# A change to a kernel

A Trainium2 kernel in Tile. Each change is traced through the code before it is run; then its result is given, and at the end why.

## The inputs

From the reference program:

~~~python
D_MODEL = 1024
BATCH = 1
SEQ = 512
DEPTH = 1
CTX_LEN = 256
GRID_W = 64
A_HEADS = 4
A_DK = 128
A_DV = 128
A_KW = A_HEADS * A_DK
A_VW = A_HEADS * A_DV
A_CHUNK = 64
B_WIDTH = 512
HYENA_ORDER = 2
HYENA_SHORT = 3
HYENA_EMB = 33
HYENA_BANDS = (HYENA_EMB - 1) // 2
HYENA_FFN = 64
HYENA_FAST_DECAY = 0.3
HYENA_SLOW_DECAY = 1.5
HYENA_TARGET = 1e-2
HYENA_SHIFT = 0.05
HYENA_L1_EPS = 1e-6
D_FF = 2816
N_MOD = 9
RMS_EPS = 1e-6
COL_V = 0
COL_FFW = COL_V + A_VW
COL_FBW = COL_FFW + A_KW
COL_Q = COL_FBW + A_KW
COL_G = COL_Q + A_KW
COL_HY = COL_G + A_VW
COL_MERGE = COL_HY + 3 * B_WIDTH
IN_COLS = COL_MERGE + 2 * D_MODEL
kernel_name = 'hgrn2_hyena_macaron_dit_layer'
_drawn_inputs = setup_inputs
def setup_inputs(seed: int = 0) -> dict:
    key = jax.random.key(seed)
    ks = jax.random.split(key, 32)
    nrm = jax.random.normal
    f32 = jnp.float32
    d = D_MODEL
    return {
        'x': nrm(ks[0], (BATCH, SEQ, d), f32),
        'c': nrm(ks[1], (BATCH, d), f32),
        'ctx': nrm(ks[2], (BATCH, CTX_LEN, d), f32),
        'c_ctx': nrm(ks[3], (d,), f32),
        'mod_w': nrm(ks[4], (DEPTH, d, N_MOD * d), f32) * d ** -0.5,
        'mod_b': nrm(ks[5], (DEPTH, N_MOD * d), f32) * 0.01,
        'ffn_w_gate': nrm(ks[6], (DEPTH, 2, d, D_FF), f32) * d ** -0.5,
        'ffn_w_up': nrm(ks[7], (DEPTH, 2, d, D_FF), f32) * d ** -0.5,
        'ffn_w_down': nrm(ks[8], (DEPTH, 2, D_FF, d), f32) * D_FF ** -0.5,
        'w_in': nrm(ks[9], (DEPTH, d, IN_COLS), f32) * d ** -0.5,
        'hgrn_lb_logits': nrm(ks[10], (DEPTH + 1, 2, A_KW), f32) * 0.1,
        'hgrn_norm_w': 1.0 + 0.1 * nrm(ks[11], (DEPTH, A_DV), f32),
        'hyena_conv_w': nrm(ks[12], (DEPTH, HYENA_SHORT, 3 * B_WIDTH), f32) * HYENA_SHORT ** -0.5,
        'hyena_conv_b': nrm(ks[13], (DEPTH, 3 * B_WIDTH), f32) * 0.01,
        'hyena_w1': nrm(ks[14], (DEPTH, HYENA_EMB, HYENA_FFN), f32) * HYENA_EMB ** -0.5,
        'hyena_b1': nrm(ks[15], (DEPTH, HYENA_FFN), f32) * 0.1,
        'hyena_freq1': 1.0 + 0.1 * nrm(ks[16], (DEPTH, HYENA_FFN), f32),
        'hyena_w2': nrm(ks[17], (DEPTH, HYENA_FFN, HYENA_FFN), f32) * HYENA_FFN ** -0.5,
        'hyena_b2': nrm(ks[18], (DEPTH, HYENA_FFN), f32) * 0.1,
        'hyena_freq2': 1.0 + 0.1 * nrm(ks[19], (DEPTH, HYENA_FFN), f32),
        'hyena_w3': nrm(ks[20], (DEPTH, HYENA_FFN, HYENA_ORDER * 2 * B_WIDTH), f32) * HYENA_FFN ** -0.5,
        'hyena_bias': nrm(ks[21], (DEPTH, HYENA_ORDER, B_WIDTH), f32),
        'w_proj_a': nrm(ks[22], (DEPTH, A_VW, d), f32) * A_VW ** -0.5,
        'w_proj_b': nrm(ks[23], (DEPTH, B_WIDTH, d), f32) * B_WIDTH ** -0.5,
        'w_out': nrm(ks[24], (DEPTH, d, d), f32) * d ** -0.5,
        'final_norm_w': 1.0 + 0.1 * nrm(ks[25], (d,), f32),
    }
def setup_inputs(seed=0):
    import zlib
    import numpy as np
    out = dict(_drawn_inputs(seed))
    spreads = {}
    factors = {'ctx': 26.515,
     'c_ctx': 8.0,
     'mod_b': 3.46,
     'hgrn_lb_logits': 21.868,
     'hgrn_norm_w': 2.971,
     'hyena_conv_b': 8.0,
     'hyena_freq1': 6.401,
     'hyena_freq2': 29.19}
    for name, (base, spread) in spreads.items():
        noise = np.random.default_rng([zlib.crc32(name.encode()), seed]).standard_normal(out[name].shape)
        drawn = base * np.exp(spread * noise) if base else spread * noise
        out[name] = __import__('jax').numpy.asarray(drawn.astype(out[name].dtype))
    for name, factor in factors.items():
        out[name] = (out[name] * factor).astype(out[name].dtype)
    return out
~~~

## The kernel

This version passes the check below. Parts that the changes do not touch are left out, as marked.

~~~python
import math
from contextlib import ExitStack
import numpy as np
import concourse.bass as bass
import concourse.tile as tile
from concourse import mybir
from concourse._compat import with_exitstack
F32 = mybir.dt.float32
F32R = mybir.dt.float32r
BF16 = mybir.dt.bfloat16
U8 = mybir.dt.uint8
AF = mybir.ActivationFunctionType
ALU = mybir.AluOpType
PSUM = bass.MemoryType.PSUM
DRAM = bass.MemoryType.DRAM
P = 128
L = 512
C = 256
T = L + C
D = 1024
KT = D // P
FT = 22
NH = 4
GROUPS = ((0, 8), (8, 15), (15, 22))
EPS = 1e-6
GRID_W = 64
EMB = 33
TWO_PI_A = 6.28125
TWO_PI_B = 2.0 * math.pi - 6.28125
MAGIC = 12582912.0
PI_IN = 3.1415925
MT_FFW, MT_FBW, MT_Q, MT_G, MT_HY, MT_MA, MT_MB = 4, 8, 12, 16, 20, 32, 40
S_MODB, S_LB, S_NW, S_CW, S_CB, S_FNW = 0, 72, 88, 89, 125, 137
S_COLS = 145
class Clock:
    def __init__(self):
        self.pe = 0.0
        self.vec = 0.0
    def step(self, cost):
        pe, vec = cost
        self.pe += pe
        if vec:
            self.vec = max(self.vec, self.pe) + vec
    def fill(self, filler):
        c = next(filler, None)
        if c is None:
            return False
        self.pe += c[0]
        self.vec = max(self.vec, self.pe - c[0]) + c[1]
        return True
# ... lines 51 to 66 left out
def layer_kernel(ctx: ExitStack, tc: tile.TileContext, a: dict, out: bass.AP):
    nc = tc.nc
    V, A, G, PE = nc.vector, nc.scalar, nc.gpsimd, nc.tensor
    const = ctx.enter_context(tc.tile_pool(name="const", bufs=1))
    wp = ctx.enter_context(tc.tile_pool(name="wp", bufs=1))
    mx = ctx.enter_context(tc.tile_pool(name="mx", bufs=1))
    psp = ctx.enter_context(tc.tile_pool(name="psp", bufs=1, space=PSUM))
    dr = ctx.enter_context(tc.tile_pool(name="dr", bufs=1, space=DRAM))
    def ps(name):
        return psp.tile([P, 512], F32, tag="ps", name=name, bufs=8)
    def c8(name, dims, dt=F32):
        return mx.tile([P] + dims, dt, tag="c8", name=name, bufs=8)
    def c4(name, dims, dt=F32):
        return mx.tile([P] + dims, dt, tag="c4", name=name, bufs=8)
    def c2(name, dims, dt=F32):
        return mx.tile([P] + dims, dt, tag="c2", name=name, bufs=15)
    def c1(name, dims, dt=F32):
        return mx.tile([P] + dims, dt, tag="c1", name=name, bufs=8)
    def load(dst, src):
        nc.sync.dma_start(out=dst, in_=src)
    def store(dst, src):
        nc.sync.dma_start(out=dst, in_=src)
    def split(hi, lo, x):
        A.copy(hi, x)
        V.tensor_tensor(out=lo, in0=x, in1=hi.bitcast(F32), op=ALU.subtract)
    def raw_tile(name):
        return wp.tile([P, 1024], F32, tag="wraw", name=name, bufs=3)
    RING, ONE8, TWO4 = range(3)
    hold = lambda x, kinds: [y + (k,) for y, k in zip(x, kinds)]
    plan = []
    for g, (f0, f1) in enumerate(GROUPS):
        plan += [(a[w][0, ft], 1024) for ft in range(f0, f1) for w in ("wg", "wu")]
        down = [(a["wd"][0, dm, :, f0 * P:f1 * P], (f1 - f0) * P) for dm in range(KT)]
        plan += hold(down, [ONE8] * 3 + [RING] * 5) + down[3:6] if g == len(GROUPS) - 1 else down
    plan += [None] * 52
    plan += [(a["w_pa"][i], 1024) for i in range(4)]
    plan += hold([(a["w_out"][dm], 1024) for dm in range(KT)], [ONE8] * 2 + [TWO4] * 4 + [RING] * 2)
    for g, (f0, f1) in enumerate(GROUPS):
        gu = [(a[w][1, ft], 1024) for ft in range(f0, f1) for w in ("wg", "wu")]
# ... lines 106 to 116 left out
    def allowed(f):
        if f[0] == "z":
            return f[1] == 0 or (state["conv"] and f[1] - state["heads"] < 3)
        if f[0] == "pb":
            return ("z", 3, 1) in state["done"] and state["heads"] > 1
        return True
# ... lines 123 to 138 left out
    def prefetch(ahead=2):
        while wstate["next"] < len(plan) and len(wstate["held"]) < ahead:
            src, cols, *kind = plan[wstate["next"]] or choose()
            wstate["next"] += 1
            raw = raw_tile("wraw")
            load(raw[:, :cols], src)
            if kind == [ONE8]:
                both = c8("wkeep", [2, 1024], F32R)
                hi, lo = both[:, 0], both[:, 1]
            elif kind == [TWO4]:
                hi, lo = (c4("wkeep", [1024], F32R) for _ in range(2))
            else:
                hi = wp.tile([P, 1024], F32R, tag="whi", name="whi", bufs=3)
                lo = wp.tile([P, 1024], F32R, tag="wlo", name="wlo", bufs=3)
            split(hi[:, :cols], lo[:, :cols], raw[:, :cols])
            wstate["held"].append((hi, lo))
    def weights(ahead=2):
        prefetch(max(ahead, 1))
        return wstate["held"].pop(0)
    def mm3(outs, whi, wlo, xs, first, last):
        for o, (xhi, xlo) in zip(outs, xs):
            PE.matmul(o, whi, xhi, start=first, stop=False)
            PE.matmul(o, whi, xlo, start=False, stop=False)
        for o, (xhi, xlo) in zip(outs, xs):
            PE.matmul(o, wlo, xhi, start=False, stop=last)
    sm = const.tile([P, S_COLS], F32, name="sm")
    load(sm, a["smalls"])
    cT = const.tile([P, KT, 2], F32, name="cT")
    load(cT, a["cT"])
    cvr = mx.tile([1, 2 * D], F32, tag="c8", name="cvr", bufs=8)
    load(cvr, a["cvec"])
    pe_r = const.tile([P, 4, 8], F32, name="pe_r")
    load(pe_r, a["pos_r"])
    pe_c = c1("pe_c", [4, 64])
    load(pe_c, a["pos_c"])
    ident = const.tile([P, P], F32, name="ident")
    load(ident, a["ident"])
    ones = const.tile([P, P], F32, name="ones")
    V.memset(ones, 1.0)
    eps_t = const.tile([P, 1], F32, name="eps_t")
    V.memset(eps_t, EPS)
    m_lat = const.tile([P, 72], F32, name="m_lat")
    m_ctx = const.tile([P, 40], F32, name="m_ctx")
    h2s = const.tile([64, 516], F32, name="h2s")
    sm64 = const.tile([64, 68], F32, name="sm64")
    masks = const.tile([P, 7, P], U8, name="masks")
    nhi = const.tile([P, KT, L], F32R, name="nhi")
    nlo = const.tile([P, KT, L], F32R, name="nlo")
    h_dram = dr.tile([P, KT, L], F32, name="h_dram")
    k_dram = dr.tile([2, 2, 2, P, 4 * 256], F32, name="k_dram")
    x1_dram = dr.tile([4, P, 512], F32, name="x1_dram")
    x2_dram = dr.tile([4, P, L], F32, name="x2_dram")
    th_dram = dr.tile([16, P, L], F32, name="th_dram")
    oa_dram = dr.tile([NH, P, L], F32, name="oa_dram")
    sg_dram = dr.tile([NH, P, L], F32, name="sg_dram")
    hl = [c8("hl", [4, L]) for _ in range(2)]
    hc = c8("hc", [KT, C])
    for i in range(2):
        load(hl[i], a["xT"][:, 4 * i:4 * i + 4])
    load(hc, a["ctxT"])
    lbt = const.tile([P, 6, 8], F32, name="lbt")
    l0, l1 = sm[:, S_LB:S_LB + 8], sm[:, S_LB + 8:S_LB + 16]
    V.tensor_tensor(out=lbt[:, 0], in0=l0, in1=l1, op=ALU.max)
    V.tensor_tensor(out=lbt[:, 1], in0=l0, in1=lbt[:, 0], op=ALU.subtract)
    V.tensor_tensor(out=lbt[:, 2], in0=l1, in1=lbt[:, 0], op=ALU.subtract)
    A.activation(lbt[:, 1:3], lbt[:, 1:3], AF.Exp)
    V.tensor_tensor(out=lbt[:, 3], in0=lbt[:, 1], in1=lbt[:, 2], op=ALU.add)
    V.reciprocal(out=lbt[:, 3], in_=lbt[:, 3])
    V.tensor_tensor(out=lbt[:, 0], in0=lbt[:, 1], in1=lbt[:, 3], op=ALU.mult)
    V.tensor_scalar(out=lbt[:, 4], in0=lbt[:, 0], scalar1=-0.5, scalar2=0.5, op0=ALU.mult, op1=ALU.add)
    V.tensor_scalar(out=lbt[:, 5], in0=lbt[:, 0], scalar1=0.5, scalar2=0.5, op0=ALU.mult, op1=ALU.add)
    lb_c1, lb_c0 = lbt[:, 4], lbt[:, 5]
    lb_n1 = const.tile([P, 8], F32, name="lb_n1")
    V.tensor_scalar_mul(out=lb_n1, in0=lb_c1, scalar1=-1.0)
    A.activation(cT, cT, AF.Silu)
    cvb = c8("cvb", [2, D])
    for i in range(4):
        p_ = ps("ps_cv")
        PE.matmul(p_, ones[0:1, :], cvr[:, i * 512:i * 512 + 512], start=True, stop=True)
        A.activation(cvb[:, i // 2, (i % 2) * 512:(i % 2) * 512 + 512], p_, AF.Silu)
    junk = c8("junk", [2048])
    def mod_tile(j, dm, both, alloc=None):
        raw = alloc("wmod", [1024]) if alloc else raw_tile("wmod")
        load(raw, a["mod_w"][j * 8 + dm])
        col = j * 8 + dm
        for i, m in enumerate((m_lat, m_ctx) if both else (m_lat,)):
            V.scalar_tensor_tensor(out=junk[:, 0:1024], in0=raw, scalar=1.0, in1=cvb[:, i], op0=ALU.mult, op1=ALU.mult,
                                   accum_out=m[:, col:col + 1])
    def mod_fin(j, both):
        cs = slice(j * 8, j * 8 + 8)
        for m in (m_lat, m_ctx) if both else (m_lat,):
            V.tensor_tensor(out=m[:, cs], in0=m[:, cs], in1=sm[:, S_MODB + j * 8:S_MODB + j * 8 + 8], op=ALU.add)
            if j in (1, 4, 7):
                V.tensor_scalar_add(out=m[:, cs], in0=m[:, cs], scalar1=1.0)
            if j in (2, 5, 8):
                V.tensor_scalar_mul(out=m[:, cs], in0=m[:, cs], scalar1=0.5)
    def mod_steps():
        for j in range(2, 9):
            for dm in range(8):
                mod_tile(j, dm, j < 5)
                if dm == 7:
                    mod_fin(j, j < 5)
                yield
    def hk(hs, kt):
        return hs[kt // 4][:, kt % 4] if isinstance(hs, list) else hs[:, kt]
    def sq_add(acc, x, kt, alloc, n, eng=None):
        if kt == 0:
            A.activation(acc, x, AF.Square)
            return
        t = alloc("sq", [n])
        A.activation(t, x, AF.Square)
        if eng is G:
            G.tensor_tensor(out=acc, in0=acc, in1=t, op=ALU.add)
        else:
            V.tensor_tensor(out=acc, in0=acc, in1=t, op=ALU.add)
    def rstd_steps(acc, n, name, res):
        k = n // P
        p_ = ps("ps_sum")
        for c in range(k):
            PE.matmul(p_[:, c:c + 1], acc[:, c * P:c * P + P], ones[:, 0:1], start=True, stop=True)
        rr = const.tile([P, 4], F32, tag="rr", name="rr", bufs=2)
        A.activation(rr[:, 0:k], p_[:, 0:k], AF.Sqrt, bias=eps_t, scale=1.0 / D)
        V.reciprocal(out=rr[:, 0:k], in_=rr[:, 0:k])
        dg = c2("dg", [4, P])
        for c in range(k):
            V.tensor_scalar_mul(out=dg[:, c], in0=ident, scalar1=rr[:, c:c + 1])
        yield
        pr = ps("ps_rb")
        for c in range(k):
            PE.matmul(pr[:, c * P:c * P + P], ones, dg[:, c], start=True, stop=True)
        r = (c2 if n > 256 else c1)(name, [n])
        A.copy(r, pr[:, 0:n])
        res.append(r)
        yield
    def modulate(hs, r, s, ohi, olo, m, js, jm, alloc, on_pool=False):
        n = s.stop - s.start
        for kt in range(KT):
            cs = m[:, jm * 8 + kt:jm * 8 + kt + 1]
            ch = m[:, js * 8 + kt:js * 8 + kt + 1]
            t = alloc("mt", [n])
            if on_pool:
                G.tensor_tensor(out=t, in0=hk(hs, kt)[:, s], in1=r, op=ALU.mult)
                A.activation(t, t, AF.Identity, bias=ch, scale=cs)
                A.copy(ohi[:, kt, s], t)
                G.tensor_tensor(out=olo[:, kt, s], in0=t, in1=ohi[:, kt, s].bitcast(F32), op=ALU.subtract)
            else:
                V.scalar_tensor_tensor(out=t, in0=hk(hs, kt)[:, s], scalar=cs, in1=r, op0=ALU.mult, op1=ALU.mult)
                A.activation(ohi[:, kt, s], t, AF.Identity, bias=ch)
                V.scalar_tensor_tensor(out=olo[:, kt, s], in0=t, scalar=ch, in1=ohi[:, kt, s].bitcast(F32),
                                       op0=ALU.add, op1=ALU.subtract)
            yield
    def norm_steps(acc, hs, s, ohi, olo, m, js, jm, alloc, on_pool=False):
        res = []
        yield from rstd_steps(acc, s.stop - s.start, "r", res)
        yield from modulate(hs, res[0], s, ohi, olo, m, js, jm, alloc, on_pool)
    def adv(gen, n=1):
        for _ in range(n):
            next(gen, None)
    LS, CS_ = slice(0, L), slice(0, C)
    def gate_up(ws, xs, pss):
        whi, wlo = ws
        for kt in range(KT):
            ks = slice(kt * P, kt * P + P)
            mm3(pss, whi[:, ks], wlo[:, ks], [(hi[:, kt, s], lo[:, kt, s]) for hi, lo, s in xs], kt == 0, kt == KT - 1)
    def hidden(pg, pu, n, alloc, alloc2):
        sg = alloc("sg", [n])
        md = alloc("md", [n])
        mid = alloc2("mid", [2, n], F32R)
        A.activation(sg, pg, AF.Silu)
        V.tensor_tensor(out=md, in0=pu, in1=sg, op=ALU.mult)
        split(mid[:, 0], mid[:, 1], md)
        return mid
    def down(ws, mids, outs):
        whi, wlo = ws
        nf = len(mids)
        for i in range(nf):
            ks = slice(i * P, i * P + P)
            mm3(outs, whi[:, ks], wlo[:, ks], mids[i], i == 0, i == nf - 1)
    def residual(hs, dm, s, p_, m, jg):
        x = hk(hs, dm)[:, s]
        V.scalar_tensor_tensor(out=x, in0=p_, scalar=m[:, jg * 8 + dm:jg * 8 + dm + 1], in1=x, op0=ALU.mult, op1=ALU.add)
    chi = c8("chi", [KT, C], F32R)
    clo = c8("clo", [KT, C], F32R)
    acc = c2("acc", [L])
    accc = c1("accc", [C])
    for kt in range(KT):
        v3 = hk(hl, kt).rearrange("p (r w) -> p r w", w=GRID_W)
        if kt < 4:
            e = pe_r[:, kt, :].unsqueeze(2).broadcast_to([P, 8, GRID_W])
        else:
            e = pe_c[:, kt - 4, :].unsqueeze(1).broadcast_to([P, 8, GRID_W])
        V.tensor_tensor(out=v3, in0=v3, in1=e, op=ALU.add)
        sq_add(acc, hk(hl, kt), kt, c2, L, G)
    for kt in range(KT):
        sq_add(accc, hc[:, kt], kt, c1, C, G)
    rl, rx = [], []
    stats = [rstd_steps(acc, L, "r", rl), rstd_steps(accc, C, "rc", rx)]
    pm1 = [ps("ps_m1") for _ in range(2)]
    for i in range(8):
        mod_tile(0, i, True, c4)
        raw = c4("wmod1", [1024])
        load(raw, a["mod_w1"][i])
        for q in range(2):
            PE.matmul(pm1[q][0:2, :], cT[:, i], raw[:, q * 512:q * 512 + 512], start=i == 0, stop=i == 7)
        if i >= 6:
            adv(stats[0])
            adv(stats[1])
    mrow = mx.tile([2, D], F32, tag="c8", name="mrow", bufs=8)
    for q in range(2):
        A.copy(mrow[:, q * 512:q * 512 + 512], pm1[q][0:2, :])
    prefetch()
    p_ = ps("ps_mt")
    for dm in range(8):
        PE.matmul(p_[:, 2 * dm:2 * dm + 2], mrow[:, dm * P:dm * P + P], ident[0:2, 0:2], start=True, stop=True)
    pv = p_[:, 0:16].rearrange("p (d i) -> p d i", i=2)
    V.tensor_copy(m_lat[:, 8:16], pv[:, :, 0])
    V.tensor_copy(m_ctx[:, 8:16], pv[:, :, 1])
    mod_fin(1, True)
    mod_fin(0, True)
    g1 = modulate(hl, rl[0], LS, nhi, nlo, m_lat, 0, 1, c2)
    g2 = modulate(hc, rx[0], CS_, chi, clo, m_ctx, 0, 1, c1, True)
    for _ in range(KT):
        adv(g1)
        adv(g2)
    def filter_net():
        mf = raw_tile("mf")
        load(mf[:, 0:896], a["masks"])
        V.tensor_copy(masks.rearrange("p l s -> p (l s)"), mf[:, 0:896])
        load(sm64, a["smalls64"])
        zw = raw_tile("zw")
        load(zw[0:EMB, 0:512], a["zT"])
        load(zw[0:EMB, 512:576], a["hy_w1"])
        yield
        def sine_layer(dst, p_, b, fr):
            u, kk = junk[0:64, 1024:1536], junk[0:64, 1536:2048]
            V.tensor_scalar(out=u, in0=p_[:64, :], scalar1=b, scalar2=fr, op0=ALU.add, op1=ALU.mult)
            V.tensor_scalar(out=kk, in0=u, scalar1=1.0 / (2.0 * math.pi), scalar2=MAGIC, op0=ALU.mult, op1=ALU.add)
            V.tensor_scalar_sub(out=kk, in0=kk, scalar1=MAGIC)
            V.scalar_tensor_tensor(out=u, in0=kk, scalar=-TWO_PI_A, in1=u, op0=ALU.mult, op1=ALU.add)
            V.scalar_tensor_tensor(out=u, in0=kk, scalar=-TWO_PI_B, in1=u, op0=ALU.mult, op1=ALU.add)
            V.tensor_scalar(out=u, in0=u, scalar1=PI_IN, scalar2=-PI_IN, op0=ALU.min, op1=ALU.max)
            A.activation(dst, u, AF.Sin)
        p1 = ps("ps_f1")
        PE.matmul(p1[:64, :], zw[0:EMB, 512:576], zw[0:EMB, 0:512], start=True, stop=True)
        h1 = raw_tile("h1")[0:64, 0:512]
        sine_layer(h1, p1, sm64[:, 64:65], sm64[:, 65:66])
        yield
        p2 = ps("ps_f2")
        PE.matmul(p2[:64, :], sm64[:, 0:64], h1, start=True, stop=True)
        V.memset(h2s[:, 0:1], 0.0)
        sine_layer(h2s[:, 1:513], p2, sm64[:, 66:67], sm64[:, 67:68])
        yield
    def background():
        mods = mod_steps()
        for _ in filter_net():
            yield
            adv(mods)
            yield
            adv(mods)
            yield
        yield from mods
    bg = background()
    lat_x, ctx_x = (nhi, nlo, LS), (chi, clo, CS_)
    for gi, (f0, f1) in enumerate(GROUPS):
        ml, mc = [], []
        for ft in range(f0, f1):
            pss = []
            for _ in range(2):
                pl, pc = ps("ps_gl"), ps("ps_gc")
                gate_up(weights(), [lat_x, ctx_x], [pl, pc[:, 0:C]])
                pss.append((pl, pc[:, 0:C]))
            ml.append(hidden(pss[0][0], pss[1][0], L, c2, c4))
            mc.append(hidden(pss[0][1], pss[1][1], C, c1, c2))
            adv(bg, 1 if ft < 3 else 3)
        lx = [[(x[:, 0], x[:, 1])] for x in ml]
        cx = [[(x[:, 0], x[:, 1])] for x in mc]
        if gi < len(GROUPS) - 1:
            for dm in range(KT):
                pl, pc = ps("ps_dl"), ps("ps_dc")
                down(weights(), [x + y for x, y in zip(lx, cx)], [pl, pc[:, 0:C]])
                residual(hl, dm, LS, pl, m_lat, 2)
                residual(hc, dm, CS_, pc[:, 0:C], m_ctx, 2)
            continue
        for _ in bg:
            pass
        acc = c2("acc", [L])
        kept = []
        for dm in range(KT):
            pl = ps("ps_dl")
            kept.append(weights(min(2, KT - dm)))
            down(kept[dm], lx, [pl])
            residual(hl, dm, LS, pl, m_lat, 2)
            sq_add(acc, hk(hl, dm), dm, c2, L)
            store(h_dram[:, dm], hk(hl, dm))
        accc = c1("accc", [C])
        nl = norm_steps(acc, hl, LS, nhi, nlo, m_lat, 3, 4, c2)
        for n, dm in enumerate((6, 7, 0, 1, 2, 3, 4, 5)):
            pc = ps("ps_dc")
            prefetch(1 if n == 0 else 2)
            down(weights() if n >= 5 else kept[dm], cx, [pc[:, 0:C]])
            if n >= 1:
                adv(nl, 1 if n < 3 else 2)
# ... lines 441 to 443 left out
    deferred = []
    def flush(all_=False):
        for d in list(deferred):
            d[0] -= 1
            if d[0] <= 0 or all_:
                deferred.remove(d)
                d[1]()
    PU = 8 * 3 * 0.2158
# ... lines 452 to 460 left out
                vts["ps"] = [ps("ps_v") for _ in range(6)]
# ... lines 462 to 494 left out
        xs = [lat_x, ctx_x] if kind == "z" and f[2] < 2 else [lat_x]
        pss = [ps("ps_w")] + [ps("ps_wc")[:, 0:C] for _ in xs[1:]]
        whi, wlo = weights()
        cost = PU / 2 if len(xs) == 1 else PU * 0.77
        for kt in range(KT):
# ... lines 500 to 503 left out
        pc = pss[0]
# ... lines 505 to 560 left out
    def fill_all():
        for _ in range(52):
            prefetch()
            f = chosen.pop(0)
            for c in fill_tile(f):
                yield c
                flush()
            state["done"].add(f)
        flush(True)
    fill = fill_all()
    ck = Clock()
    def need(f):
        while f not in state["done"]:
            ck.fill(fill)
        flush(True)
# ... lines 576 to 578 left out
    def context_norm():
        yield 0.0, 8.0
        for _ in norm_steps(accc, hc, CS_, chi, clo, m_ctx, 3, 4, c1):
            yield 0.2, 1.2
    fhi = c8("fhi", [4, 2, 256], F32R)
    flo = c8("flo", [4, 2, 256], F32R)
    for i in range(4):
        raw = raw_tile("traw")
        load(raw[:, 0:512], a["dft"][i].rearrange("p j f -> p (j f)"))
        split(fhi[:, i].rearrange("p j f -> p (j f)"), flo[:, i].rearrange("p j f -> p (j f)"), raw[:, 0:512])
    def ftab(par, cs, j, f):
        s = slice(f * P, f * P + P)
        return fhi[:, par * 2 + cs, j, s], flo[:, par * 2 + cs, j, s]
    def filters():
        def operands(hh, o):
            cs = slice(hh * 256, hh * 256 + 256)
            w3 = mx.tile([64, 2, 256], F32, tag="c2", name="w3", bufs=15)
            load(w3, a["hy_w3"][:, 2 * o:2 * o + 2, cs])
            hyb = c1("hyb", [256])
            load(hyb, a["hy_bias"][o, cs].partition_broadcast(P))
            wl = mx.tile([1, 256], F32, tag="c1", name="wl", bufs=8)
            load(wl, a["win_last"][:, cs])
            return w3, hyb, wl
        def window(hh, q4):
            win = c2("win", [2, 256])
            load(win, a["win"][hh, q4])
            return win
# ... lines 606 to 609 left out
        for u, (hh, o) in enumerate(units):
# ... lines 611 to 646 left out
                la = mx.tile([1, 256], F32, tag="c1", name="la", bufs=8)
# ... lines 648 to 682 left out
    for i in range(2):
        raw = raw_tile("traw")
        load(raw[:, 0:512], a["dft"][4 + i].rearrange("p j f -> p (j f)"))
        split(ihi[:, i].rearrange("p j f -> p (j f)"), ilo[:, i].rearrange("p j f -> p (j f)"), raw[:, 0:512])
    def itab(par, cs, j, s):
        if par == 0:
            return ihi[:, cs, j, s], ilo[:, cs, j, s]
        return fhi[:, 2 + cs, j, s], flo[:, 2 + cs, j, s]
# ... lines 691 to 769 left out
    def view(tl, off, dims):
        return bass.AP(tensor=tl.tensor, offset=tl.offset + off, ap=[tl.ap[0]] + [list(d) for d in dims])
    oa = {}
    def head(hd):
        hs = slice(hd * P, hd * P + P)
        F, KR, q_ = (heads[hd][k] for k in ("F", "KR", "q"))
        vt = lambda c: vts["v"][c // 2][:, c % 2, hs]
        QA = c4("QA", [2, L])
# ... lines 778 to 780 left out
        V.tensor_tensor(out=kd, in0=KR[:, 0, 0:L], in1=KR[:, 1, 0:L], op=ALU.add)
        yield 0.0, 2.0
        sc = c2("sc", [4, P])
        p_ = ps("ps_s")
# ... lines 785 to 787 left out
        V.tensor_tensor(out=sc, in0=p_.rearrange("p (c t) -> p c t", c=4),
                        in1=ident.unsqueeze(1).broadcast_to([P, 4, P]), op=ALU.mult)
        tcur, nb = F, T
        def merged(lv):
            b = 1 << lv
            km = c2("km", [L])
            A.copy(km.rearrange("p (j h i) -> p j h i", h=2, i=b),
                   view(KR, 0, ([2 * b, L // (2 * b)], [T + b, 2], [1, b])))
            return km
# ... lines 797 to 839 left out
        S = [St[:, 0], St[:, 1]]
        p_ = ps("ps_s0")
# ... lines 842 to 862 left out
        ssq = const.tile([P, 4], F32, tag="ssq", name="ssq", bufs=2)
# ... lines 864 to 866 left out
        A.activation(ssq, ssq, AF.Sqrt, bias=eps_t, scale=1.0 / P)
        V.reciprocal(out=ssq, in_=ssq)
# ... lines 869 to 877 left out
        V.scalar_tensor_tensor(out=g_, in0=pt, scalar=sm[:, S_NW:S_NW + 1], in1=g_, op0=ALU.mult, op1=ALU.mult)
# ... lines 879 to 894 left out
    for _ in fill:
        pass
    ysp = [[c8("ysp", [4, L], F32R) for _ in range(2)] for _ in range(2)]
    for i in range(4):
        whi, wlo = weights()
        for k2 in range(2):
# ... lines 901 to 909 left out
            split(ysp[0][dm // 4][:, dm % 4], ysp[1][dm // 4][:, dm % 4], th)
    hn = [c8("hn", [4, L]) for _ in range(2)]
    HS = (slice(0, 256), slice(256, 512))
    accs, kept = [], []
    for half, s in enumerate(HS):
        ac = c1("ach", [256])
        accs.append(ac)
        n0 = norm_steps(accs[0], hn, HS[0], nhi, nlo, m_lat, 6, 7, c1)
        for n, dm in enumerate(range(KT) if half == 0 else (6, 7, 0, 1, 2, 3, 4, 5)):
            if half == 0:
                kept.append(weights(min(2, KT - dm)))
            elif n >= 4:
                prefetch(2 if n < 6 else 4)
# ... lines 923 to 936 left out
    early, kept = [], []
    adv(n0, 8)
    n1 = norm_steps(accs[1], hn, HS[1], nhi, nlo, m_lat, 6, 7, c1)
    for i in range(4):
        early.append(ps("ps_e1"))
        kept.append(weights(4 - i))
        gate_up(kept[i], [(nhi, nlo, HS[0])], [early[i][:, HS[0]]])
        adv(n1, 1 if i < 2 else 8)
    for kt in range(KT):
        ks = slice(kt * P, kt * P + P)
        for i in range(4):
            mm3([early[i][:, HS[1]]], kept[i][0][:, ks], kept[i][1][:, ks], [(nhi[:, kt, HS[1]], nlo[:, kt, HS[1]])],
                kt == 0, kt == KT - 1)
    for gi, (f0, f1) in enumerate(GROUPS):
        ml = []
        for ft in range(f0, f1):
            if ft < 2:
                pss = early[2 * ft:2 * ft + 2]
            else:
                pss = []
                for _ in range(2):
                    pl = ps("ps_gl")
# ... lines 959 to 968 left out
        accs, kept = [], []
        def finish(half):
            s = HS[half]
            r = []
            yield from rstd_steps(accs[half], 256, "r", r)
            for dm in range(KT):
                t = c1("fo", [256])
                V.scalar_tensor_tensor(out=t, in0=hk(hn, dm)[:, s], scalar=sm[:, S_FNW + dm:S_FNW + dm + 1], in1=r[0],
                                       op0=ALU.mult, op1=ALU.mult)
                load(out[dm, :, s], t)
                yield
        for half, s in enumerate(HS):
            ac = c1("ach", [256])
            accs.append(ac)
            hx = [[(x[:, 0, s], x[:, 1, s])] for x in ml]
            fin = finish(0)
            for n, dm in enumerate(range(KT) if half == 0 else (6, 7, 0, 1, 2, 3, 4, 5)):
                pl = ps("ps_dl")
                if half == 0:
# ... lines 988 to 994 left out
        for _ in finish(1):
# ... lines 996 to 1022 left out
    ac = np.arange(GRID_W, dtype=f32)[:, None] * omega
# ... lines 1024 to 1027 left out
    masks = np.stack([(x >> l) == 1 for l in range(7)], axis=1).astype(f32)
# ... lines 1029 to 1033 left out
def _arrays(i):
    i = {k: np.asarray(v) for k, v in i.items()}
    def fmaj(w):
        n = w.shape[-1] // 128
        return w.reshape(-1, 128, n, 128).transpose(2, 1, 0, 3).reshape(n, 128, -1)
# ... lines 1039 to 1047 left out
    smalls64 = np.concatenate([
        i["hyena_w2"][0], i["hyena_b1"][0][:, None], i["hyena_freq1"][0][:, None],
        i["hyena_b2"][0][:, None], i["hyena_freq2"][0][:, None]], axis=1)
    d = {
        "xT": i["x"][0].T.reshape(8, 128, 512).transpose(1, 0, 2),
        "ctxT": i["ctx"][0].T.reshape(8, 128, 256).transpose(1, 0, 2),
        "cvec": np.stack([i["c"][0], i["c_ctx"]]).reshape(1, 2048),
        "cT": np.stack([i["c"][0], i["c_ctx"]]).reshape(2, 8, 128).transpose(2, 1, 0),
        "mod_w1": i["mod_w"][0][:, 1024:2048].reshape(8, 128, 1024),
        "smalls": smalls, "smalls64": smalls64,
        "mod_w": i["mod_w"][0].T.reshape(72, 128, 1024),
        "wg": np.stack([fmaj(w) for w in i["ffn_w_gate"][0]]),
        "wu": np.stack([fmaj(w) for w in i["ffn_w_up"][0]]),
        "wd": np.stack([fmaj(w) for w in i["ffn_w_down"][0]]),
        "w_in": fmaj(w_in),
# ... lines 1063 to 1072 left out
def _build(arrays):
    import concourse.bacc as bacc
    nc = bacc.Bacc("TRN2", target_bir_lowering=False, num_devices=1)
    aps = {k: nc.dram_tensor(f"in_{k}", v.shape, mybir.dt.from_np(v.dtype), kind="ExternalInput").ap()
           for k, v in arrays.items()}
    out = nc.dram_tensor("out_T", (8, 128, 512), F32, kind="ExternalOutput").ap()
    with tile.TileContext(nc, schedule_with_timeline_sim=True) as tc:
        layer_kernel(tc, aps, out)
    return nc
def kernel(**inputs):
    from concourse.bass_utils import run_bass_kernel_spmd
    arrays = _arrays(inputs)
    nc = _build(arrays)
    r = run_bass_kernel_spmd(nc, [{f"in_{k}": v for k, v in arrays.items()}], core_ids=[0])
    o = np.asarray(r.results[0]["out_T"]).reshape(1024, 512)
    return np.ascontiguousarray(o.T)[None]
~~~

## The check

Each version is built for the chip and then run in the instruction-level simulator with its race detector on. The run must end, and the outputs must be finite and agree with the reference within bounds. A version can fail by a data race, a semaphore race, a deadlock, NaN or inf, wrong values, a read of memory that it has not written, or a refusal by the build. The simulator fills memory that was never written with NaN and refuses most reads of bytes that still belong to an earlier tile. Tile gives a tile its slot at its first write; tiles of one tag take their slots in the order in which the code first writes them, while other ready work may be reordered; a deadlock over slots is found when the kernel is built. The race detector takes semaphore waits and drains, with what follows from them, as order. Queue order serves between TensorE's matmuls and transposes, except in the row-tile case below; on another engine it does not order a compute instruction's write after an earlier compute instruction's read, whatever the distance. It also counts as data races, when nothing orders them, two engines on one PSUM bank and 32-partition quadrant, reads included; two matmuls from different row tiles of one tiling mode into one bank and quadrant; and two Pool instructions in which different Q7 cores both read or both write the same 16 partitions, the cores being counted from each operand's start partition. A wait on an engine's compute instruction covers its earlier compute instructions. Most reads of SBUF or PSUM bytes last written under another tensor's name are refused, padding included.

## Change 1, to the kernel above

~~~diff
--- before.py
+++ after.py
@@ -95,7 +95,8 @@
     hold = lambda x, kinds: [y + (k,) for y, k in zip(x, kinds)]
     plan = []
     for g, (f0, f1) in enumerate(GROUPS):
-        plan += [(a[w][0, ft], 1024) for ft in range(f0, f1) for w in ("wg", "wu")]
+        gu = [(a[w][0, ft], 1024) for ft in range(f0, f1) for w in ("wg", "wu")]
+        plan += hold(gu[:4], [RING] * 3 + [TWO4]) + gu[4:] if g == 0 else gu
         down = [(a["wd"][0, dm, :, f0 * P:f1 * P], (f1 - f0) * P) for dm in range(KT)]
         plan += hold(down, [ONE8] * 3 + [RING] * 5) + down[3:6] if g == len(GROUPS) - 1 else down
     plan += [None] * 52
@@ -165,9 +166,7 @@
     load(sm, a["smalls"])
     cT = const.tile([P, KT, 2], F32, name="cT")
     load(cT, a["cT"])
-    cvr = mx.tile([1, 2 * D], F32, tag="c8", name="cvr", bufs=8)
-    load(cvr, a["cvec"])
-    pe_r = const.tile([P, 4, 8], F32, name="pe_r")
+    pe_r = c1("pe_r", [4, 8])
     load(pe_r, a["pos_r"])
     pe_c = c1("pe_c", [4, 64])
     load(pe_c, a["pos_c"])
@@ -195,73 +194,78 @@
     hc = c8("hc", [KT, C])
     for i in range(2):
         load(hl[i], a["xT"][:, 4 * i:4 * i + 4])
-    load(hc, a["ctxT"])
+    cvb = c8("cvb", [2, D])
+    load(cvb, a["cvec"].partition_broadcast(P))
+    A.activation(cT, cT, AF.Silu)
+    A.activation(cvb, cvb, AF.Silu)
     lbt = const.tile([P, 6, 8], F32, name="lbt")
-    l0, l1 = sm[:, S_LB:S_LB + 8], sm[:, S_LB + 8:S_LB + 16]
-    V.tensor_tensor(out=lbt[:, 0], in0=l0, in1=l1, op=ALU.max)
-    V.tensor_tensor(out=lbt[:, 1], in0=l0, in1=lbt[:, 0], op=ALU.subtract)
-    V.tensor_tensor(out=lbt[:, 2], in0=l1, in1=lbt[:, 0], op=ALU.subtract)
-    A.activation(lbt[:, 1:3], lbt[:, 1:3], AF.Exp)
-    V.tensor_tensor(out=lbt[:, 3], in0=lbt[:, 1], in1=lbt[:, 2], op=ALU.add)
-    V.reciprocal(out=lbt[:, 3], in_=lbt[:, 3])
-    V.tensor_tensor(out=lbt[:, 0], in0=lbt[:, 1], in1=lbt[:, 3], op=ALU.mult)
-    V.tensor_scalar(out=lbt[:, 4], in0=lbt[:, 0], scalar1=-0.5, scalar2=0.5, op0=ALU.mult, op1=ALU.add)
-    V.tensor_scalar(out=lbt[:, 5], in0=lbt[:, 0], scalar1=0.5, scalar2=0.5, op0=ALU.mult, op1=ALU.add)
     lb_c1, lb_c0 = lbt[:, 4], lbt[:, 5]
     lb_n1 = const.tile([P, 8], F32, name="lb_n1")
-    V.tensor_scalar_mul(out=lb_n1, in0=lb_c1, scalar1=-1.0)
-    A.activation(cT, cT, AF.Silu)
-    cvb = c8("cvb", [2, D])
-    for i in range(4):
-        p_ = ps("ps_cv")
-        PE.matmul(p_, ones[0:1, :], cvr[:, i * 512:i * 512 + 512], start=True, stop=True)
-        A.activation(cvb[:, i // 2, (i % 2) * 512:(i % 2) * 512 + 512], p_, AF.Silu)
+    def recurrence_bounds():
+        l0, l1 = sm[:, S_LB:S_LB + 8], sm[:, S_LB + 8:S_LB + 16]
+        V.tensor_tensor(out=lbt[:, 0], in0=l0, in1=l1, op=ALU.max)
+        V.tensor_tensor(out=lbt[:, 1], in0=l0, in1=lbt[:, 0], op=ALU.subtract)
+        V.tensor_tensor(out=lbt[:, 2], in0=l1, in1=lbt[:, 0], op=ALU.subtract)
+        A.activation(lbt[:, 1:3], lbt[:, 1:3], AF.Exp)
+        V.tensor_tensor(out=lbt[:, 3], in0=lbt[:, 1], in1=lbt[:, 2], op=ALU.add)
+        V.reciprocal(out=lbt[:, 3], in_=lbt[:, 3])
+        V.tensor_tensor(out=lbt[:, 0], in0=lbt[:, 1], in1=lbt[:, 3], op=ALU.mult)
+        V.tensor_scalar(out=lbt[:, 4], in0=lbt[:, 0], scalar1=-0.5, scalar2=0.5, op0=ALU.mult, op1=ALU.add)
+        V.tensor_scalar(out=lbt[:, 5], in0=lbt[:, 0], scalar1=0.5, scalar2=0.5, op0=ALU.mult, op1=ALU.add)
+        V.tensor_scalar_mul(out=lb_n1, in0=lb_c1, scalar1=-1.0)
     junk = c8("junk", [2048])
-    def mod_tile(j, dm, both, alloc=None):
-        raw = alloc("wmod", [1024]) if alloc else raw_tile("wmod")
-        load(raw, a["mod_w"][j * 8 + dm])
-        col = j * 8 + dm
-        for i, m in enumerate((m_lat, m_ctx) if both else (m_lat,)):
-            V.scalar_tensor_tensor(out=junk[:, 0:1024], in0=raw, scalar=1.0, in1=cvb[:, i], op0=ALU.mult, op1=ALU.mult,
-                                   accum_out=m[:, col:col + 1])
-    def mod_fin(j, both):
-        cs = slice(j * 8, j * 8 + 8)
-        for m in (m_lat, m_ctx) if both else (m_lat,):
-            V.tensor_tensor(out=m[:, cs], in0=m[:, cs], in1=sm[:, S_MODB + j * 8:S_MODB + j * 8 + 8], op=ALU.add)
-            if j in (1, 4, 7):
-                V.tensor_scalar_add(out=m[:, cs], in0=m[:, cs], scalar1=1.0)
-            if j in (2, 5, 8):
-                V.tensor_scalar_mul(out=m[:, cs], in0=m[:, cs], scalar1=0.5)
+    def dot(raw, i, res):
+        return V.scalar_tensor_tensor(out=junk[:, 0:1024], in0=raw, scalar=1.0, in1=cvb[:, i], op0=ALU.mult, op1=ALU.mult,
+                               accum_out=res)
     def mod_steps():
         for j in range(2, 9):
-            for dm in range(8):
-                mod_tile(j, dm, j < 5)
-                if dm == 7:
-                    mod_fin(j, j < 5)
+            ms = (m_lat, m_ctx) if j < 5 else (m_lat,)
+            for dm in range(0, KT, 2):
+                raw = c8("wmod", [2, 1024])
+                nc.gpsimd.dma_start(out=raw, in_=a["mod_w"][j * 8 + dm:j * 8 + dm + 2].rearrange("n p k -> p n k"))
                 yield
+                for k in range(2):
+                    for i, m in enumerate(ms):
+                        col = j * 8 + dm + k
+                        tc.keep_in_program_order(dot(raw[:, k], i, m[:, col:col + 1]))
+                if dm == KT - 2:
+                    cs = slice(j * 8, j * 8 + 8)
+                    for m in ms:
+                        V.tensor_tensor(out=m[:, cs], in0=m[:, cs], in1=sm[:, S_MODB + j * 8:S_MODB + j * 8 + 8],
+                                        op=ALU.add)
+                        if j in (4, 7):
+                            V.tensor_scalar_add(out=m[:, cs], in0=m[:, cs], scalar1=1.0)
+                        if j in (2, 5, 8):
+                            V.tensor_scalar_mul(out=m[:, cs], in0=m[:, cs], scalar1=0.5)
+    LS, CS_ = slice(0, L), slice(0, C)
     def hk(hs, kt):
         return hs[kt // 4][:, kt % 4] if isinstance(hs, list) else hs[:, kt]
-    def sq_add(acc, x, kt, alloc, n, eng=None):
-        if kt == 0:
-            A.activation(acc, x, AF.Square)
+    def sq_add(acc, x, n, alloc, cols):
+        if n == 0:
+            acc.append(alloc("acc", [cols]))
+            A.activation(acc[0], x, AF.Square)
             return
-        t = alloc("sq", [n])
+        t = alloc("sq", [cols])
         A.activation(t, x, AF.Square)
-        if eng is G:
-            G.tensor_tensor(out=acc, in0=acc, in1=t, op=ALU.add)
+        if n == KT - 1:
+            acc.append(t)
         else:
-            V.tensor_tensor(out=acc, in0=acc, in1=t, op=ALU.add)
+            V.tensor_tensor(out=acc[0], in0=acc[0], in1=t, op=ALU.add)
     def rstd_steps(acc, n, name, res):
         k = n // P
         p_ = ps("ps_sum")
         for c in range(k):
-            PE.matmul(p_[:, c:c + 1], acc[:, c * P:c * P + P], ones[:, 0:1], start=True, stop=True)
+            for i, x in enumerate(acc):
+                PE.matmul(p_[:, c:c + 1], x[:, c * P:c * P + P], ones[:, 0:1], start=i == 0, stop=i == len(acc) - 1)
+        yield from rstd_of(p_, k, name, res)
+    def rstd_of(p_, k, name, res):
+        n = k * P
         rr = const.tile([P, 4], F32, tag="rr", name="rr", bufs=2)
         A.activation(rr[:, 0:k], p_[:, 0:k], AF.Sqrt, bias=eps_t, scale=1.0 / D)
         V.reciprocal(out=rr[:, 0:k], in_=rr[:, 0:k])
         dg = c2("dg", [4, P])
-        for c in range(k):
-            V.tensor_scalar_mul(out=dg[:, c], in0=ident, scalar1=rr[:, c:c + 1])
+        V.tensor_tensor(out=dg[:, 0:k], in0=ident.unsqueeze(1).broadcast_to([P, k, P]),
+                        in1=rr[:, 0:k].unsqueeze(2).broadcast_to([P, k, P]), op=ALU.mult)
         yield
         pr = ps("ps_rb")
         for c in range(k):
@@ -270,34 +274,31 @@
         A.copy(r, pr[:, 0:n])
         res.append(r)
         yield
-    def modulate(hs, r, s, ohi, olo, m, js, jm, alloc, on_pool=False):
-        n = s.stop - s.start
-        for kt in range(KT):
-            cs = m[:, jm * 8 + kt:jm * 8 + kt + 1]
-            ch = m[:, js * 8 + kt:js * 8 + kt + 1]
-            t = alloc("mt", [n])
-            if on_pool:
-                G.tensor_tensor(out=t, in0=hk(hs, kt)[:, s], in1=r, op=ALU.mult)
-                A.activation(t, t, AF.Identity, bias=ch, scale=cs)
-                A.copy(ohi[:, kt, s], t)
-                G.tensor_tensor(out=olo[:, kt, s], in0=t, in1=ohi[:, kt, s].bitcast(F32), op=ALU.subtract)
-            else:
-                V.scalar_tensor_tensor(out=t, in0=hk(hs, kt)[:, s], scalar=cs, in1=r, op0=ALU.mult, op1=ALU.mult)
-                A.activation(ohi[:, kt, s], t, AF.Identity, bias=ch)
-                V.scalar_tensor_tensor(out=olo[:, kt, s], in0=t, scalar=ch, in1=ohi[:, kt, s].bitcast(F32),
-                                       op0=ALU.add, op1=ALU.subtract)
-            yield
-    def norm_steps(acc, hs, s, ohi, olo, m, js, jm, alloc, on_pool=False):
+    def modulate(kt, hs, r, s, ohi, olo, ch, cs, alloc, on_pool=False):
+        t = alloc("mt", [s.stop - s.start])
+        if on_pool:
+            G.tensor_tensor(out=t, in0=hk(hs, kt)[:, s], in1=r, op=ALU.mult)
+            A.activation(t, t, AF.Identity, bias=ch, scale=cs)
+            A.copy(ohi[:, kt, s], t)
+            G.tensor_tensor(out=olo[:, kt, s], in0=t, in1=ohi[:, kt, s].bitcast(F32), op=ALU.subtract)
+        else:
+            V.scalar_tensor_tensor(out=t, in0=hk(hs, kt)[:, s], scalar=cs, in1=r, op0=ALU.mult, op1=ALU.mult)
+            A.activation(ohi[:, kt, s], t, AF.Identity, bias=ch)
+            V.scalar_tensor_tensor(out=olo[:, kt, s], in0=t, scalar=ch, in1=ohi[:, kt, s].bitcast(F32),
+                                   op0=ALU.add, op1=ALU.subtract)
+    def norm_steps(acc, hs, s, ohi, olo, m, js, jm, alloc):
         res = []
         yield from rstd_steps(acc, s.stop - s.start, "r", res)
-        yield from modulate(hs, res[0], s, ohi, olo, m, js, jm, alloc, on_pool)
+        for kt in range(KT):
+            ch, cs = (m[:, j * 8 + kt:j * 8 + kt + 1] for j in (js, jm))
+            modulate(kt, hs, res[0], s, ohi, olo, ch, cs, alloc)
+            yield
     def adv(gen, n=1):
         for _ in range(n):
             next(gen, None)
-    LS, CS_ = slice(0, L), slice(0, C)
-    def gate_up(ws, xs, pss):
+    def gate_up(ws, xs, pss, kts=range(KT)):
         whi, wlo = ws
-        for kt in range(KT):
+        for kt in kts:
             ks = slice(kt * P, kt * P + P)
             mm3(pss, whi[:, ks], wlo[:, ks], [(hi[:, kt, s], lo[:, kt, s]) for hi, lo, s in xs], kt == 0, kt == KT - 1)
     def hidden(pg, pu, n, alloc, alloc2):
@@ -319,53 +320,65 @@
         V.scalar_tensor_tensor(out=x, in0=p_, scalar=m[:, jg * 8 + dm:jg * 8 + dm + 1], in1=x, op0=ALU.mult, op1=ALU.add)
     chi = c8("chi", [KT, C], F32R)
     clo = c8("clo", [KT, C], F32R)
-    acc = c2("acc", [L])
-    accc = c1("accc", [C])
-    for kt in range(KT):
-        v3 = hk(hl, kt).rearrange("p (r w) -> p r w", w=GRID_W)
-        if kt < 4:
-            e = pe_r[:, kt, :].unsqueeze(2).broadcast_to([P, 8, GRID_W])
-        else:
-            e = pe_c[:, kt - 4, :].unsqueeze(1).broadcast_to([P, 8, GRID_W])
-        V.tensor_tensor(out=v3, in0=v3, in1=e, op=ALU.add)
-        sq_add(acc, hk(hl, kt), kt, c2, L, G)
-    for kt in range(KT):
-        sq_add(accc, hc[:, kt], kt, c1, C, G)
+    def moved(kt):
+        w0, w1 = c4("wm0", [1024]), c4("wm1", [1024])
+        load(w0, a["mod_w"][kt])
+        load(w1, a["mod_w1"][kt])
+        return w0, w1
+    mods = [moved(0)]
+    prefetch(2)
+    mods.append(moved(1))
+    prefetch(4)
+    mods.append(moved(2))
+    pick = c1("pick", [4, 4])
+    V.memset(pick, 0.0)
+    for c in range(4):
+        V.memset(pick[:, c, c:c + 1], 1.0)
     rl, rx = [], []
-    stats = [rstd_steps(acc, L, "r", rl), rstd_steps(accc, C, "rc", rx)]
-    pm1 = [ps("ps_m1") for _ in range(2)]
-    for i in range(8):
-        mod_tile(0, i, True, c4)
-        raw = c4("wmod1", [1024])
-        load(raw, a["mod_w1"][i])
-        for q in range(2):
-            PE.matmul(pm1[q][0:2, :], cT[:, i], raw[:, q * 512:q * 512 + 512], start=i == 0, stop=i == 7)
-        if i >= 6:
-            adv(stats[0])
-            adv(stats[1])
-    mrow = mx.tile([2, D], F32, tag="c8", name="mrow", bufs=8)
-    for q in range(2):
-        A.copy(mrow[:, q * 512:q * 512 + 512], pm1[q][0:2, :])
-    prefetch()
-    p_ = ps("ps_mt")
-    for dm in range(8):
-        PE.matmul(p_[:, 2 * dm:2 * dm + 2], mrow[:, dm * P:dm * P + P], ident[0:2, 0:2], start=True, stop=True)
-    pv = p_[:, 0:16].rearrange("p (d i) -> p d i", i=2)
-    V.tensor_copy(m_lat[:, 8:16], pv[:, :, 0])
-    V.tensor_copy(m_ctx[:, 8:16], pv[:, :, 1])
-    mod_fin(1, True)
-    mod_fin(0, True)
-    g1 = modulate(hl, rl[0], LS, nhi, nlo, m_lat, 0, 1, c2)
-    g2 = modulate(hc, rx[0], CS_, chi, clo, m_ctx, 0, 1, c1, True)
-    for _ in range(KT):
-        adv(g1)
-        adv(g2)
+    def first_sums(x, n, alloc, pos, p_):
+        for kt in range(KT):
+            if pos:
+                v3 = hk(x, kt).rearrange("p (r w) -> p r w", w=GRID_W)
+                if kt < 4:
+                    e = pe_r[:, kt, :].unsqueeze(2).broadcast_to([P, 8, GRID_W])
+                else:
+                    e = pe_c[:, kt - 4, :].unsqueeze(1).broadcast_to([P, 8, GRID_W])
+                V.tensor_tensor(out=v3, in0=v3, in1=e, op=ALU.add)
+            t = alloc("sq", [n])
+            A.activation(t, hk(x, kt), AF.Square)
+            for c in range(n // P):
+                PE.matmul(p_[:, 0:4], t[:, c * P:c * P + P], pick[:, c], start=kt == 0 and c == 0,
+                          stop=kt == KT - 1 and c == n // P - 1)
+    pl, pc = ps("ps_sum"), ps("ps_sum")
+    first_sums(hl, L, c2, True, pl)
+    for _ in rstd_of(pl, 4, "r", rl):
+        pass
+    first_sums(hc, C, c1, False, pc)
+    for _ in rstd_of(pc, 2, "rc", rx):
+        pass
+    m01 = const.tile([P, KT, 2, 2], F32, name="m01")
+    def first_norm(kt):
+        w0, w1 = mods.pop(0)
+        p_ = ps("ps_m1")
+        for i in range(KT):
+            PE.matmul(p_[:, 0:2], w1[:, i * P:i * P + P], cT[:, i], start=i == 0, stop=i == KT - 1)
+        for i in range(2):
+            dot(w0, i, m01[:, kt, 0, i:i + 1])
+        b0, b1 = (sm[:, S_MODB + 8 * j + kt:S_MODB + 8 * j + kt + 1] for j in range(2))
+        V.tensor_scalar_add(out=m01[:, kt, 0], in0=m01[:, kt, 0], scalar1=b0)
+        V.tensor_scalar(out=m01[:, kt, 1], in0=p_[:, 0:2], scalar1=b1, scalar2=1.0, op0=ALU.add, op1=ALU.add)
+        if kt + 3 < KT:
+            mods.append(moved(kt + 3))
+        modulate(kt, hl, rl[0], LS, nhi, nlo, m01[:, kt, 0, 0:1], m01[:, kt, 1, 0:1], c2)
+        modulate(kt, hc, rx[0], CS_, chi, clo, m01[:, kt, 0, 1:2], m01[:, kt, 1, 1:2], c1, True)
     def filter_net():
-        mf = raw_tile("mf")
-        load(mf[:, 0:896], a["masks"])
-        V.tensor_copy(masks.rearrange("p l s -> p (l s)"), mf[:, 0:896])
+        mf = c8("mf", [896])
+        load(mf, a["masks"])
         load(sm64, a["smalls64"])
-        zw = raw_tile("zw")
+        yield
+        V.tensor_copy(masks.rearrange("p l s -> p (l s)"), mf)
+        yield
+        zw = c8("zw", [2048])
         load(zw[0:EMB, 0:512], a["zT"])
         load(zw[0:EMB, 512:576], a["hy_w1"])
         yield
@@ -380,7 +393,7 @@
             A.activation(dst, u, AF.Sin)
         p1 = ps("ps_f1")
         PE.matmul(p1[:64, :], zw[0:EMB, 512:576], zw[0:EMB, 0:512], start=True, stop=True)
-        h1 = raw_tile("h1")[0:64, 0:512]
+        h1 = zw[0:64, 1024:1536]
         sine_layer(h1, p1, sm64[:, 64:65], sm64[:, 65:66])
         yield
         p2 = ps("ps_f2")
@@ -390,26 +403,43 @@
         yield
     def background():
         mods = mod_steps()
-        for _ in filter_net():
-            yield
+        for _ in range(5):
             adv(mods)
             yield
-            adv(mods)
-            yield
+        yield from filter_net()
         yield from mods
     bg = background()
     lat_x, ctx_x = (nhi, nlo, LS), (chi, clo, CS_)
     for gi, (f0, f1) in enumerate(GROUPS):
         ml, mc = [], []
+        first = []
+        if gi == 0:
+            kept = [weights(4 - i) for i in range(4)]
+            first_norm(0)
+            pl, pc = [ps("ps_gl") for _ in range(4)], [ps("ps_gc")[:, 0:C] for _ in range(2)]
+            for kt in range(KT):
+                if kt + 1 < KT:
+                    first_norm(kt + 1)
+                for i in range(4):
+                    gate_up(kept[i], [lat_x, ctx_x] if i < 2 else [lat_x], [pl[i], pc[i]] if i < 2 else [pl[i]], (kt,))
+            prefetch(2)
+            recurrence_bounds()
+            for i in range(2, 4):
+                pc.append(ps("ps_gc")[:, 0:C])
+                gate_up(kept[i], [ctx_x], [pc[i]])
+            first = list(zip(pl, pc))
         for ft in range(f0, f1):
             pss = []
             for _ in range(2):
+                if first:
+                    pss.append(first.pop(0))
+                    continue
                 pl, pc = ps("ps_gl"), ps("ps_gc")
                 gate_up(weights(), [lat_x, ctx_x], [pl, pc[:, 0:C]])
                 pss.append((pl, pc[:, 0:C]))
+                adv(bg)
             ml.append(hidden(pss[0][0], pss[1][0], L, c2, c4))
             mc.append(hidden(pss[0][1], pss[1][1], C, c1, c2))
-            adv(bg, 1 if ft < 3 else 3)
         lx = [[(x[:, 0], x[:, 1])] for x in ml]
         cx = [[(x[:, 0], x[:, 1])] for x in mc]
         if gi < len(GROUPS) - 1:
@@ -418,10 +448,11 @@
                 down(weights(), [x + y for x, y in zip(lx, cx)], [pl, pc[:, 0:C]])
                 residual(hl, dm, LS, pl, m_lat, 2)
                 residual(hc, dm, CS_, pc[:, 0:C], m_ctx, 2)
+                adv(bg)
             continue
         for _ in bg:
             pass
-        acc = c2("acc", [L])
+        acc = []
         kept = []
         for dm in range(KT):
             pl = ps("ps_dl")
@@ -430,7 +461,7 @@
             residual(hl, dm, LS, pl, m_lat, 2)
             sq_add(acc, hk(hl, dm), dm, c2, L)
             store(h_dram[:, dm], hk(hl, dm))
-        accc = c1("accc", [C])
+        accc = []
         nl = norm_steps(acc, hl, LS, nhi, nlo, m_lat, 3, 4, c2)
         for n, dm in enumerate((6, 7, 0, 1, 2, 3, 4, 5)):
             pc = ps("ps_dc")
@@ -912,7 +943,7 @@
     HS = (slice(0, 256), slice(256, 512))
     accs, kept = [], []
     for half, s in enumerate(HS):
-        ac = c1("ach", [256])
+        ac = []
         accs.append(ac)
         n0 = norm_steps(accs[0], hn, HS[0], nhi, nlo, m_lat, 6, 7, c1)
         for n, dm in enumerate(range(KT) if half == 0 else (6, 7, 0, 1, 2, 3, 4, 5)):
@@ -943,10 +974,8 @@
         gate_up(kept[i], [(nhi, nlo, HS[0])], [early[i][:, HS[0]]])
         adv(n1, 1 if i < 2 else 8)
     for kt in range(KT):
-        ks = slice(kt * P, kt * P + P)
         for i in range(4):
-            mm3([early[i][:, HS[1]]], kept[i][0][:, ks], kept[i][1][:, ks], [(nhi[:, kt, HS[1]], nlo[:, kt, HS[1]])],
-                kt == 0, kt == KT - 1)
+            gate_up(kept[i], [(nhi, nlo, HS[1])], [early[i][:, HS[1]]], (kt,))
     for gi, (f0, f1) in enumerate(GROUPS):
         ml = []
         for ft in range(f0, f1):
@@ -975,10 +1004,10 @@
                 t = c1("fo", [256])
                 V.scalar_tensor_tensor(out=t, in0=hk(hn, dm)[:, s], scalar=sm[:, S_FNW + dm:S_FNW + dm + 1], in1=r[0],
                                        op0=ALU.mult, op1=ALU.mult)
-                load(out[dm, :, s], t)
+                store(out[dm, :, s], t)
                 yield
         for half, s in enumerate(HS):
-            ac = c1("ach", [256])
+            ac = []
             accs.append(ac)
             hx = [[(x[:, 0, s], x[:, 1, s])] for x in ml]
             fin = finish(0)
@@ -1051,9 +1080,9 @@
     d = {
         "xT": i["x"][0].T.reshape(8, 128, 512).transpose(1, 0, 2),
         "ctxT": i["ctx"][0].T.reshape(8, 128, 256).transpose(1, 0, 2),
-        "cvec": np.stack([i["c"][0], i["c_ctx"]]).reshape(1, 2048),
+        "cvec": np.stack([i["c"][0], i["c_ctx"]]),
         "cT": np.stack([i["c"][0], i["c_ctx"]]).reshape(2, 8, 128).transpose(2, 1, 0),
-        "mod_w1": i["mod_w"][0][:, 1024:2048].reshape(8, 128, 1024),
+        "mod_w1": fmaj(i["mod_w"][0][:, 1024:2048]),
         "smalls": smalls, "smalls64": smalls64,
         "mod_w": i["mod_w"][0].T.reshape(72, 128, 1024),
         "wg": np.stack([fmaj(w) for w in i["ffn_w_gate"][0]]),
~~~

### Trace

1. Hunks in order.
 - The plan tags the first four gate/up weights RING×3, TWO4.
 - `cvr` goes; `pe_r` moves to tag c1; `cvb` is a broadcast DMA into c8.
 - The lower-bound arithmetic moves into `recurrence_bounds()`.
 - `mod_tile`/`mod_fin` become `dot` and a new `mod_steps`, with `wmod` in c8, a Pool-queue DMA and `tc.keep_in_program_order`.
 - `sq_add` fills a list; `rstd_of` is split out; `dg` is one broadcast multiply.
 - `modulate` handles one kt; `gate_up` takes `kts`.
 - `moved`, `pick`, `first_sums`, `m01` and `first_norm` replace the opening.
 - `mf` and `zw` move from wraw to c8; `h1` sits inside `zw`.
 - `background` takes five `mods` steps, then the filter net, then the rest.
 - Group 0 interleaves its first four matrices; `adv(bg)` moves.
 - `acc`, `accc`, `ac` become lists; `cvec` and `mod_w1` change layout.

2. Layouts. `fmaj` of the [1024,1024] slice gives [8,128,1024], so `w1[:, i*P:i*P+P]` is contraction tile i for output tile kt. With `cT[:, i]` of [128,2], the sum over i = 0..7 is output tile kt for both conditions. `m01[:, kt, 1]` adds b1 and 1.0, as `mod_fin(1)` did; shift column 0 adds b0. `cvec` [2,1024] broadcast over partitions fills `cvb` [128,2,1024] whole. The values agree.

3. Does `first_sums` lose a column through the start flag? It writes `p_[:, 0:4]` each time, with start only at kt=0, c=0. `pick[:, c]` is one in column c and zero elsewhere, so the c=0 matmul overwrites all four columns and later ones add. Latent ends at kt=7, c=3; context uses c=0..1 and reads columns 0:2. In `rstd_steps`, each column finishes its two-term group before the next start clears bits; the Trainium skill's PSUM page says that start clears bits, not data. Correct.

4. PSUM tag, eight slots. At kt=0 the held tiles become pl[0..3] and pc[0..1], six banks. The `ps_m1` tiles rotate over the other two, each freed by `V.tensor_scalar(out=m01[:, kt, 1], in0=p_[:, 0:2]...`. After kt=7, pc[2] and pc[3] bring the total to eight; the ft=0 hidden calls free four before ft=2 asks. One tile per bank keeps the interleaved groups apart.

5. Weight ring and c4. `prefetch(4)` has written whi/wlo three times and `wkeep` twice in c4. Calls weights(4), (3), (2), (1) pop without fetching. `prefetch(2)` after the kt loop reuses the slots of kept[0] and kept[1], both finished there; kept[2]'s slot is wanted only at the second matrix of ft=2, after its context pass. c4 holds three pairs from `moved` plus two for `wkeep`: exactly eight. `moved(3)` waits on the matmuls and dots of first_norm(0), written earlier. The later eight `mid` tiles find all slots released. No cycle.

6. List sums. `sq_add` appends at n=0 and n=7; generators run lazily, after the fill, in the printed calls. The half-loop calls are left out, but they needed index 0 first under the old form too. `context_norm` now holds two c1 tiles; later c1 use is partly left out.

7. First reads. Columns 0:16 of m_lat and m_ctx are no longer written. Printed later norms use js,jm of 3,4 and 6,7, and residual uses 2, so no printed read meets them. `h1` overwrites zw[0:64, 1024:1536] before the p2 matmul reads it. `lbt` is written in group 0, before any recurrence.

8. c8, eight slots of 8 KiB. Live through group 0: hl ×2, hc, cvb, junk, chi, clo. That is seven, and hl, hc, chi, clo, cvb and junk all have later uses. One slot remains. Calls of `adv(bg)`:
 - 1: wmod(2,0) takes the slot.
 - 2: its dots, then wmod(2,2).
 - 3 and 4: wmod(2,4), then wmod(2,6).
 - 5: dots of (2,6), finish of j=2, and then, before the yield, wmod(3,0) is loaded. Its dots lie after that yield.
 - 6: `filter_net` begins with `mf = c8(...)` and `load(mf, a["masks"])`.

9. Who frees a slot for mf? Only wmod(3,0) can. Its reads are the dots emitted when `yield from mods` resumes, at call 11 (five filter yields fill calls 6 to 10). So mf's first write needs dots that stand later in the code than mf's reader, `V.tensor_copy(masks..., mf)`, and later than zw's loads, matmul and sine layer.

10. Can those dots be moved ahead? Ordinary ready work may be, and their inputs (raw, cvb) are ready; junk[:, 0:1024] is disjoint from the sine columns 1024:2048. But each is wrapped: `tc.keep_in_program_order(dot(...))`. Read by its name, the dot stays behind earlier Vector instructions, among them the masks copy. Then the dot waits on the copy, the copy on the mf load, the load on the slot, and the slot on the dot. If the wrapper ordered only wrapped instructions among themselves, the dots could pass the copy and the cycle would open; its definition is not shown.

11. Is j=2 ready for residual, and do ONE8 tiles fit? j=2 ends at call 5, before group 0's down pass. The background has 33 yields, so call 34 ends it, at the end of group 1's gate pass (12+8+14). ONE8 tiles come in group 2, after cvb and junk are released. These places are sound, and the old filter net avoided the conflict by using wraw for mf, zw and wmod.

12. Weighing. Arithmetic, PSUM and weight slots hold. The sole serious fault is the single spare c8 slot, held by wmod(3,0) across `filter_net`, with the freeing dots pinned to program order. The forecast is a slot deadlock found while building; the remaining doubt is how far the ordering wrapper reaches.

Verdict before the run: it deadlocks (chance of passing: 40 in 100).

### Result

The version read memory that it had not written, or went out of bounds.

~~~text
RuntimeError: Attempt to read data for sbuf tensor hc_99 (id: 22) accessed memory that's uninitialized
~~~

## Trying a fix

The simulator refuses a read of `hc_99`, id 22, because its bytes were never written. `hc = c8("hc", [KT, C])` still creates the context tile, but the second hunk of the opening deletes `load(hc, a["ctxT"])` and puts the load of `cvb` in its place. No other printed line fills `hc`. Then `first_sums(hc, C, c1, False, pc)` squares `hk(x, kt)` for each kt, and the Pool form of `modulate` multiplies the same slices. The first printed write is the in-place `residual(hc, dm, CS_, pc[:, 0:C], m_ctx, 2)`, which comes later and itself reads `hc`. Step 8 only counts `hc` as live; no step noticed the lost load. A repair must supply `ctxT` before `first_sums`, so one load beside those of `hl` serves every reader. The tiles `cvb`, `pe_r`, `pick`, `mf` and `zw` keep their writes.

~~~diff
--- before.py
+++ after.py
@@ -195,4 +195,5 @@
     for i in range(2):
         load(hl[i], a["xT"][:, 4 * i:4 * i + 4])
+    load(hc, a["ctxT"])
     cvb = c8("cvb", [2, D])
     load(cvb, a["cvec"].partition_broadcast(P))
~~~

The load fills all KT by C columns that the squares, `modulate` and `residual` read, and Tile orders those readers after it. The risk is the c8 count: an early first write makes `hc` surely the seventh long-lived tile, so `mf` needs the slot of `wmod` for j=3. The failed run did get through the build, which speaks for the dots being movable, but a late slot for `hc` could have hidden that deadlock. A pass is more likely than not. Chance of passing: 70 in 100.

The patched version passed the check.

The run confirms that the missing load was the only fault this check finds in change 1, and the patch cures it; it was not run on a chip. Nothing of the change is given up: `hc` is read in from DRAM again, as before the change. The feared shortage of c8 slots did not stop the build, though the run does not show in which order the `wmod` dots were placed. No other printed place needs mending.

## Why change 1 failed

The deciding rule is the check's: memory must be written before it is read. Before the change, `load(hc, a["ctxT"])` stood ahead of every reader, and Tile made them wait for it. The order that Tile adds cannot supply a write that the code no longer has.

A chip would be harmed too (not run): the code never gives it the context input, so norm, FFN and residual of the context stream would work on leftover SBUF bytes.

The trace in hindsight. Step 7, headed "First reads", looked at m_lat, m_ctx, `h1` and `lbt` and never at hc. Step 1 recorded "`cvb` is a broadcast DMA into c8" and passed over the deleted line `-    load(hc, a["ctxT"])` in the same stretch of the diff. Listing the writers of hc before `first_sums(hc, ...)` would have shown none.

Step 8 counted hc among seven live c8 tiles. A tile gets its slot at its first write. In the failing version hc is read before its first printed write, the later residual, so by that rule it held no slot at call 6.

The patched version writes hc early, so step 8's count of seven holds there, and it still passes. The cycle of steps 9 and 10 therefore does not close. Step 10's own alternative, an order narrower than the wrapper's name suggests, would explain it, but the definition is not shown. Step 12's "sole serious fault" was no fault, and its forecast of a slot deadlock was wrong. Its sentence that the arithmetic holds was false too, since the context stream had no input.

To carry over. When a hunk moves or replaces input loads, list each deleted load's destination tile and find its new writer before its first reader. Count a tile as holding a slot only from its first write, and do not rest a deadlock on the name of a wrapper whose definition is not shown.
